# Two-layer conditioned transformer with mLSTM, Fourier, latent attention and routed experts

A Trainium2 kernel in Tile, and a series of changes to it. Each change is traced through the code, then its result is given.

Each of the two layers scales and shifts the 1024-row state `XT` by chunks of `mod`, runs mLSTM, Fourier and latent attention, projects the result back, and routes 512 tokens and, in layer 0 alone, also 256 context tokens to 16 experts. Matrix products that need fp32 accuracy split each operand into a float32r high part and a remainder, and `mm3` sums three products in PSUM. The modulation chunks come from `ada`, two half products collected in `arow` and then turned by `ada_end`; fillers spread these calls between other matmuls. Working tiles rotate through tag `s3`, PSUM tiles through `big` (3 slots) and `sm` (2 slots), and weights arrive by DMA in `arr`, `ring` and the `raw` pools. Tile places every semaphore, and a tile's slot is free once all accesses to the tile are done.

## The inputs

The reference program's inputs, by name, type and shape:

~~~text
x: float32 [1, 512, 1024]
c: float32 [1, 1024]
ctx: float32 [1, 256, 1024]
c_ctx: float32 [1024]
ada_w: float32 [2, 1024, 6144]
ada_b: float32 [2, 6144]
norm1_g: float32 [2, 1024]
norm2_g: float32 [2, 1024]
w_in: float32 [2, 1024, 1968]
m_conv_w: float32 [2, 3, 512]
m_conv_b: float32 [2, 512]
m_ib: float32 [2, 2, 4]
m_fb: float32 [2, 2, 4]
m_norm_g: float32 [2, 256]
a_qnorm_g: float32 [2, 384]
a_wq_up: float32 [2, 384, 768]
a_kvnorm_g: float32 [2, 256]
a_wkv_up: float32 [2, 256, 1024]
w_out: float32 [2, 1024, 1024]
router_w: float32 [2, 1024, 16]
e_w_gate: float32 [2, 16, 1024, 1024]
e_w_up: float32 [2, 16, 1024, 1024]
e_w_down: float32 [2, 16, 1024, 1024]
final_g: float32 [1024]
~~~

## The kernel

This version passes the check below. Parts that the changes do not touch are left out, as marked.

~~~python
import math
from contextlib import ExitStack
import numpy as np
import concourse.bass as bass
import concourse.tile as tile
from concourse import mybir
F = mybir.dt.float32
R = mybir.dt.float32r
U32 = mybir.dt.uint32
AF = mybir.ActivationFunctionType
OP = mybir.AluOpType
AX = mybir.AxisListType
L = 2
D = 1024
TX = 512
TC = 256
T = TX + TC
NT = T // 128
KD = D // 128
NE = 16
CAPX = 64
CAPC = 32
CAP = CAPX + CAPC
SEGS = ((0, TX), (TX, TC))
EPS = 1e-6
BIG = 1e30
ACTS = "natural_log_exp_and_others"
V_ADAB, V_N1, V_N2, V_CW, V_CB, V_QN, V_KVN, V_MN = 0, 48, 56, 64, 76, 80, 83, 85
V_IB, V_FB, V_LAYER = 87, 88, 89
V_FG = L * V_LAYER
V_C = V_FG + 8
NV = V_C + 16
MT_MISC, MT_QK, MT_CKV, MT_CQ, MT_O = 0, 1, 5, 7, 10
NMT = 12
# ... lines 35 to 95 left out
def _constants():
# ... lines 97 to 126 left out
    colid = np.tile(np.arange(64, dtype=f32), 8)
# ... lines 128 to 151 left out
def run(g):
    while True:
        try:
            next(g)
        except StopIteration as e:
            return e.value
# ... lines 158 to 170 left out
def weave(a, b, rate):
    due, done = 0, [False, False]
    def step(i, g):
        try:
            next(g)
        except StopIteration:
            done[i] = True
    while not all(done):
        if not done[0]:
            step(0, a)
        due = rate + due if not done[0] else 1
        while due >= 1 and not done[1]:
            step(1, b)
            due -= 1
XB = 2
RATE = (0.6, 0.8)
LATE = 3
LAG = 5
NADA = 8
LAST = NE - 2
PLACES = (["er"] * 4 + ["arr"] * 2 + ["ring"] * 2 + ["late"] * 4, ["er"] * 7 + ["arr"] * 2 + ["ring"] * 2 + ["late"] * 4)
class _Filler:
    def __init__(self, f, layer, j, h):
        self.f, self.layer, self.j, self.h = f, layer, j, h
    def __call__(self):
        self.f(self.layer, self.j, self.h)
class _Kernel:
    def __init__(self, es, tc, io, out):
# ... lines 199 to 203 left out
        self.ps = es.enter_context(tc.tile_pool(name="ps", bufs=2, space=bass.MemoryType.PSUM))
        self.dram = es.enter_context(tc.tile_pool(name="dram", bufs=1, space=bass.MemoryType.DRAM))
        nc.scalar.preload_act_table_set(ACTS)
        self.ring = self.pool("ring", 1)
        self.arr = sb.tile([128, 4, 1024], F, name="arr")
        self.narr = 0
        self.XT = {}
        self.vec = sb.tile([128, NV], F, name="vec")
        nc.sync.dma_start(self.vec, io["vec"])
        self.ident = sb.tile([128, 128], F, name="ident")
        nc.sync.dma_start(self.ident, io["ident"])
        self.sel = sb.tile([128, 668], F, name="sel")
        nc.sync.dma_start(self.sel, io["sel"])
        self.iota = sb.tile([128, 512], F, name="iota")
        self.ones = sb.tile([128, 128], F, name="ones")
        nc.vector.memset(self.ones, 1.0)
        self.first = sb.tile([128, 4], F, name="first")
# ... lines 221 to 223 left out
        self.mod = [[sb.tile([128, 4, 2], F, name=f"mod{l}_{j}") for j in range(12)] for l in range(L)]
        self.cs = sb.tile([128, KD, 32], F, name="cs")
# ... lines 226 to 228 left out
    def pool(self, name, bufs, **kw):
        return self.es.enter_context(self.tc.tile_pool(name=name, bufs=bufs, **kw))
    def big(self):
        return self.ps.tile([128, 1024], F, name="big", tag="big", bufs=3)
    def small(self):
        return self.ps.tile([128, 512], F, name="sm", tag="sm", bufs=2)
    def mm(self, out, a, b, start, stop):
        self.nc.tensor.matmul(out, a, b, start=start, stop=stop)
    def tr(self, out, in_):
        p = in_.shape[0]
        self.nc.tensor.transpose(out, in_, self.ident[:p, :p])
    def low(self, out, x, h, eng=None):
        (eng or self.nc.vector).tensor_tensor(out=out, in0=x, in1=h.bitcast(F), op=OP.subtract)
    def copy(self, out, x):
        self.nc.scalar.activation(out, x, AF.Copy)
    def vslice(self, l, off, n=1):
        b = l * V_LAYER + off
        return self.vec[:, b:b + n]
    def newton(self, r, v, t):
        nc = self.nc
        nc.vector.scalar_tensor_tensor(t, r, -0.5, r, op0=OP.mult, op1=OP.mult)
        nc.vector.tensor_tensor(out=t, in0=t, in1=v, op=OP.mult)
        nc.vector.scalar_tensor_tensor(r, t, 1.5, r, op0=OP.add, op1=OP.mult)
    def rstd(self, r, v, t):
        nc = self.nc
        nc.scalar.activation(t, v, AF.Ln)
        nc.scalar.activation(r, t, AF.Exp, scale=-0.5)
        self.newton(r, v, t)
    def log_sigmoid(self, out, x):
        nc = self.nc
        nc.scalar.activation(out, x, AF.Abs)
        nc.scalar.activation(out, out, AF.Exp, scale=-1.0)
        nc.scalar.activation(out, out, AF.Ln, bias=1.0)
        nc.vector.scalar_tensor_tensor(out, x, 0.0, out, op0=OP.min, op1=OP.subtract)
    def place(self, i, dt=F):
        return self.sb.tile([128, XB, T], dt, name=f"X{i}", tag=f"X{i}", bufs=1)
    def load_x(self, i, src, w=slice(0, T)):
        x = self.place(i)
        for k in range(XB):
            self.XT[i * XB + k] = x[:, k]
            self.nc.sync.dma_start(x[:, k, w], src[i * XB + k, :, w])
    def scratch(self):
        self.nscr += 1
        return self.ring.tile([128, 1024], R, name="scr", tag=("wH", "wL")[self.nscr % 2], bufs=2)[:, 0:T].bitcast(F)
    def slot(self, dt=F, name="s3"):
        return self.s3.tile([128, self.slotw], dt, name=name, tag="s3", bufs=self.nslot)
    def square(self, m, x, w):
        nc = self.nc
        sq = self.slot()
        nc.scalar.activation(sq[:, w], x[:, w], AF.Square)
        s = self.sq if m else []
        if len(s) > 1:
            nc.gpsimd.tensor_tensor(out=s[0][:, w], in0=s[0][:, w], in1=s[1][:, w], op=OP.add)
        self.sq = s[0:1] + [sq]
    def rstd_cols(self, nt, dim):
# ... lines 284 to 293 left out
        else:
            row = self.sb.tile([128, 128], F, name="row", tag="arow", bufs=2)
# ... lines 296 to 298 left out
        c = self.sb.tile([128, 3, NT], F, name="rc", tag="rc", bufs=2)
# ... lines 300 to 302 left out
        return r
    def sum_rows(self, x, w, nt, first, last, scratch):
        sq = scratch()
        self.nc.scalar.activation(sq[:, w], x[:, w], AF.Square)
        self.add_rows(sq, w, nt, first, last)
    def add_rows(self, sq, w, nt, first, last):
        n = 32 * nt
        for g in range(4):
            lo, hi = max(w.start, g * n), min(w.stop, g * n + n)
            if lo < hi:
                self.mm(self.sums[32 * g:32 * g + 32, lo - g * n:hi - g * n], self.ones[:, 0:32], sq[:, lo:hi], first and lo == g * n, last and hi == g * n + n)
    def rstd_rows(self, nt, dim):
        nc = self.nc
        n = 32 * nt
        c = self.sb.tile([128, 3, 32 * NT], F, name="rr", tag="rr", bufs=1)
        v, u, r = (c[:, i, 0:n] for i in range(3))
        nc.vector.tensor_scalar(v, self.sums[:, 0:n], 1.0 / dim, EPS, op0=OP.mult, op1=OP.add)
        self.rstd(r, v, u)
        yield
        out = self.big()
        for g in range(4):
            for a, b in ((g * n, min(g * n + n, 512)), (max(g * n, 512), g * n + n)):
                if a < b:
                    self.mm(out[:, a:b], self.first[:, g:g + 1].to_broadcast([128, 128]), r[:, a - g * n:b - g * n], True, True)
        return out
    def halves(self, x, w, name="hl"):
        h, lo = self.slot(R, name + "H"), self.slot(R, name + "L")
        self.copy(h[:, w], x[:, w])
        self.low(lo[:, w], x[:, w], h[:, w])
        return h, lo
    def piece(self, src):
        raw = self.arr[:, self.narr % 4, 0:src.shape[1]]
        self.narr += 1
        self.nc.sync.dma_start(raw, src)
        return raw
    def split(self, raw, eng=None, pool=None):
        n = raw.shape[1]
        h, lo = ((pool or self.ring).tile([128, 1024], R, name=t, tag=t, bufs=2) for t in ("wH", "wL"))
        self.copy(h[:, :n], raw)
        self.low(lo[:, :n], raw, h[:, :n], eng)
        return h[:, :n], lo[:, :n]
    def fill(self, n=1):
        for _ in range(n):
            if self.fillers:
                self.fillers.pop(0)()
    def mm3(self, ps, w, h, segs, ks, last=None):
        (wh, wl), (hh, hl) = w, h
        last = ks[-1] if last is None else last
        for i in range(len(ks) + LATE):
            if i < len(ks):
                k = ks[i]
                for a, n in segs:
                    self.mm(ps[:, a:a + n], wh(k), hh(k, a, n), k == 0, False)
                    self.mm(ps[:, a:a + n], wh(k), hl(k, a, n), False, False)
            if i >= LATE:
                k = ks[i - LATE]
                for a, n in segs:
                    self.mm(ps[:, a:a + n], wl(k), hh(k, a, n), False, k == last)
    def conditioning(self):
        nc = self.nc
        c = self.vec[:, V_C:V_C + 16].rearrange("p (k s) -> p k s", s=2)
        nc.vector.memset(self.cs.rearrange("p a b -> p (a b)"), 0.0)
        cs = self.cs[:, :, 0:2]
        nc.scalar.activation(cs, c, AF.Exp, scale=-1.0)
        nc.vector.tensor_scalar(cs, cs, 1.0, None, op0=OP.add)
        nc.vector.reciprocal(cs, cs)
        nc.vector.tensor_tensor(out=cs, in0=cs, in1=c, op=OP.mult)
    def ada(self, l, j, h, pool=None, raw=None):
        nc = self.nc
        self.ada_end()
        src = self.io["ada"][l, j, h]
        if pool:
            raw = pool.tile([128, 2048], F, name="raw", tag="raw", bufs=4)
            nc.sync.dma_start(raw, src)
            raw = [raw[:, 0:1024], raw[:, 1024:2048]]
        elif not raw:
            raw = [self.piece(src[:, i * 1024:(i + 1) * 1024]) for i in range(2)]
        ps = self.small()
        for k in range(4):
            for g in range(4):
                self.mm(ps[32 * g:32 * g + 32, 0:128], self.cs[:, 4 * h + k, :], raw[k // 2][:, k % 2 * 512 + g * 128:k % 2 * 512 + (g + 1) * 128], k == 0, k == 3)
        if h == 0:
            self.arow = self.sb.tile([128, 128], F, name="arow", tag="arow", bufs=2)
            self.copy(self.arow, ps[:, 0:128])
        else:
            nc.vector.tensor_tensor(out=self.arow, in0=self.arow, in1=ps[:, 0:128], op=OP.add)
            self.ended = l, j
    def ada_end(self):
        if not self.ended:
            return
        (l, j), self.ended = self.ended, None
        pt = self.small()[:, 0:8]
        self.mm(pt, self.arow, self.sel[:, 0:8], True, True)
        bias = self.vslice(l, V_ADAB + 4 * j, 4).unsqueeze(2).to_broadcast([128, 4, 2])
        self.nc.vector.tensor_tensor(out=self.mod[l][j], in0=pt.rearrange("p (b s) -> p b s", s=2), in1=bias, op=OP.add)
        if j % 6 // 2 == 1:
            self.gain(l, j // 6, j % 2)
    def md(self, l, b, s):
        return self.mod[l][b // 4][:, b % 4, s:s + 1]
    def gain(self, l, which, p):
        nc = self.nc
        x = self.mod[l][2 + 6 * which + p]
        g = self.vslice(l, (V_N2 if which else V_N1) + 4 * p, 4)
        nc.vector.tensor_scalar(x, x, 1.0, None, op0=OP.add)
        nc.vector.tensor_tensor(out=x, in0=x, in1=g.unsqueeze(2).to_broadcast([128, 4, 2]), op=OP.mult)
    def attention(self, l):
        nc, io, tc = self.nc, self.io, self.tc
        ctxout = l < L - 1
        segs = SEGS if ctxout else SEGS[:1]
        hi = T if ctxout else TX
        nt = NT if ctxout else 4
        w = slice(0, hi)
        full = slice(0, T)
        with ExitStack() as es:
            P = lambda name, bufs=1, **kw: es.enter_context(tc.tile_pool(name=f"{name}{l}", bufs=bufs, **kw))
            if l == 0:
                home = io["xt"]
                for i in range(KD // XB):
                    self.load_x(i, home)
                self.conditioning()
                self.sums = self.small()
                for k in range(KD):
                    self.sum_rows(self.XT[k], slice(0, T), NT, k == 0, k == KD - 1, self.scratch)
            else:
                home = self.dram.tile([KD, 128, T], F, name=f"home{l}")
                for k in range(KD):
                    nc.sync.dma_start(home[k], self.XT[k])
            if l == 1:
                self.fillers = [_Filler(self.ada, 1, j, h) for j in range(4 + NADA // 2, 12) for h in range(2)]
            ess = es.enter_context(ExitStack())
            self.s3 = ess.enter_context(tc.tile_pool(name=f"s3{l}", bufs=1))
            self.nslot, self.slotw = 34, T
            if l == 0:
                self.fillers = [_Filler(self.ada, a, j, h) for a in range(L) for j in (range(4, 12) if a == 0 else range(4)) for h in range(2)]
            hH, hL = [], []
            r = run(self.rstd_rows(NT, D))
            t1 = {}
            def scale(i):
                for k in range(i * XB, i * XB + XB):
                    t1[k] = self.slot(name="t1")
                    for s, (a, n) in enumerate(SEGS):
                        nc.vector.scalar_tensor_tensor(t1[k][:, a:a + n], self.XT[k][:, a:a + n], self.md(l, 8 + k, s), r[:, a:a + n], op0=OP.mult, op1=OP.mult)
            def norm(i):
                ks = range(i * XB, i * XB + XB)
                for k in ks:
                    hH.append(self.slot(R, "hH"))
                    for s, (a, n) in enumerate(SEGS):
                        nc.scalar.activation(hH[k][:, a:a + n], t1[k][:, a:a + n], AF.Identity, bias=self.md(l, k, s))
                x = self.place(i, R)
                for k in ks:
                    hL.append(x[:, k - ks[0]])
                    for s, (a, n) in enumerate(SEGS):
                        nc.vector.scalar_tensor_tensor(hL[k][:, a:a + n], t1[k][:, a:a + n], self.md(l, k, s), hH[k][:, a:a + n].bitcast(F), op0=OP.add, op1=OP.subtract)
            hh = (lambda k, a, n: hH[k][:, a:a + n], lambda k, a, n: hL[k][:, a:a + n])
            def weights(mt):
                raw = self.piece(io["win"][l, mt // 2][:, 1024 * (mt % 2):1024 * (mt % 2) + 1024])
                return [(lambda x: lambda k: x[:, k * 128:(k + 1) * 128])(x) for x in self.split(raw, nc.gpsimd)]
            def group(mt, sg):
                ws = weights(mt)
                self.fill()
                ps = self.big()
                self.mm3(ps, ws, hh, sg, list(range(KD)))
                return ps
            begun = {}
            def begin():
                for mt in (MT_MISC, MT_QK):
                    begun[mt] = self.big(), weights(mt)
            with tc.tile_pool(name=f"ada{l}", bufs=1, side="right") as ap:
                def product(mt, i):
                    ps, ws = begun[mt]
                    self.mm3(ps, ws, hh, SEGS if mt == MT_MISC else segs, range(i * XB, i * XB + XB), KD - 1)
                if l == 0:
                    for h in range(2):
                        self.ada(0, 2, h, ap)
                    self.ada_end()
                    scale(0)
                    scale(1)
                    self.ada(0, 0, 0, ap)
                    begin()
                    self.ada(0, 0, 1, ap)
                    self.ada_end()
                    norm(0)
                    for h in range(2):
                        self.ada(0, 3, h, ap)
                    product(MT_MISC, 0)
                    self.ada_end()
                    norm(1)
                    scale(2)
# ... lines 491 to 508 left out
            mp = esr.enter_context(tc.tile_pool(name=f"mp{l}", bufs=1, side="right"))
            masks = mp.tile([128, 2, 128], F, name="masks")
# ... lines 511 to 552 left out
            va = mp.tile([128, NT, 4, 65], F, name="va")
            nc.gpsimd.memset(va, 1.0)
            y = [None] * 8
            def rest():
                def ckv(m):
                    ps = group(MT_CKV + m, SEGS)
                    ckvT.append(self.slot(name="ckvT"))
                    self.copy(ckvT[m], ps[:, 0:T])
                def cq(m):
                    ps = group(MT_CQ + m, segs)
                    cqT.append(self.slot(name="cqT"))
                    self.copy(cqT[m][:, w], ps[:, w])
                def gate(m):
                    ps = group(MT_O + m, segs)
                    self.log_sigmoid(so[m][:, w], ps[:, w])
                    nc.scalar.activation(so[m][:, w], so[m][:, w], AF.Exp)
                def do(f, m):
                    return lambda: f(m)
                for m in range(2):
                    ckv(m)
                    yield
                nkv = yield from mixed(self.latents(l, ckvT, V_KVN, full, 256), [do(cq, 0), do(cq, 1), do(cq, 2)])
                fH = [self.slot(R, "fH").rearrange("p (t c) -> p t c", c=256) for _ in range(2)]
                fL = [self.slot(R, "fL").rearrange("p (t c) -> p t c", c=256) for _ in range(2)]
                def putf(t, ps):
                    self.copy(fH[t // 3][:, t % 3], ps)
                    self.low(fL[t // 3][:, t % 3], ps, fH[t // 3][:, t % 3])
                tm = tokmajor(0, nt, putf)
                nq = yield from mixed(self.latents(l, cqT, V_QN, w, 384), [do(gate, 0), do(gate, 1)] + [lambda: next(tm, None)] * 2)
                yield from tm
                self.lat = nq, nkv, self.rotary_keys(krr)
                yield
                yield from self.values(l, nkv)
                yield from self.fourier(l, fH, fL, y, segs, lambda: self.mlstm_end(l, mp, so, y, nt, w))
# ... lines 587 to 589 left out
            ckvT, cqT = [], []
            def chain():
                yield from self.mlstm_rows(l, mp, gi, gf)
                yield from self.mlstm(l, mp, qk, va, masks, nt)
            weave(chain(), rest(), RATE[l])
            esr.close()
            self.mla(l, y, segs, w, nt, home)
            while self.fillers and self.fillers[0].layer == l:
                self.fill()
            self.ada_end()
            P = lambda name, **kw: self.em.enter_context(tc.tile_pool(name=f"{name}{l}", bufs=1, **kw))
            self.npre = 0
            if ctxout:
                self.er, self.mo = P("er", side="right"), P("mo", side="right")
                for k, t in enumerate(y):
                    y[k] = self.halves(t, w, "y")
                early = []
            else:
                self.mo = P("mo", side="right")
                yp = es.enter_context(ExitStack())
                pool = yp.enter_context(tc.tile_pool(name="yp", bufs=1, side="right"))
                for k, t in enumerate(y):
                    if k % 2 == 0:
                        place = pool.tile([128, 4, TX], R, name="yHL", tag="raw", bufs=4)
                    h, lo = (place[:, k % 2 * 2 + i] for i in range(2))
                    self.copy(h, t[:, w])
                    self.low(lo, t[:, w], h)
                    y[k] = h, lo
                ess.close()
                self.er = P("er")
                self.s3 = es.enter_context(tc.tile_pool(name="s3b", bufs=1))
                self.nslot, self.slotw = 16, TX
                early = list(range(self.places[l].index("arr")))
            self.route_begin(l, segs)
            self.xg = []
            def start(m):
                if m < len(early):
                    self.prefetch(l)
                if m == KD - 1:
                    while self.npre < self.places[l].index("late"):
                        self.prefetch(l)
            def done(m):
                self.square(m, self.XT[m], w)
                self.route_block(l, m, segs)
            self.out_proj(l, y, segs, start, done)
            if not ctxout:
                yp.close()
                self.ring2, self.rw = P("ring2", side="right"), P("rw", side="right")
            self.route_end(l, segs)
    def out_proj(self, l, y, segs, loaded, done):
        hl = [lambda k, a, n, i=i: y[k][i][:, a:a + n] for i in range(2)]
        for m in range(KD):
            raw = self.piece(self.io["wout"][l, m // 2][:, m % 2 * 1024:m % 2 * 1024 + 1024])
            ws = [(lambda x: lambda k: x[:, k * 128:(k + 1) * 128])(x) for x in self.split(raw, self.nc.gpsimd)]
            loaded(m)
            ps = self.big()
            self.mm3(ps, ws, hl, segs, list(range(KD)))
            for s, (a, n) in enumerate(segs):
                x = self.XT[m][:, a:a + n]
                self.nc.vector.scalar_tensor_tensor(x, ps[:, a:a + n], self.md(l, 16 + m, s), x, op0=OP.mult, op1=OP.add)
            done(m)
    def mlstm_rows(self, l, mp, gi, gf):
# ... lines 652 to 654 left out
        cmask = rw("cmask")
        nc.sync.dma_start(cmask, self.io["cmask"])
        ch = lambda t: t.rearrange("p (c s) -> p c s", s=128)
        nc.vector.tensor_scalar(gf, gf, self.vec[0:40, l * V_LAYER + V_FB:l * V_LAYER + V_FB + 1], None, op0=OP.add)
# ... lines 659 to 663 left out
        M = rw("M")
        m = mp.tile([40, 8], F, name="m")
# ... lines 666 to 671 left out
        G = [self.slot(name=f"G{d}") for d in range(2)]
# ... lines 673 to 675 left out
        def put(dst, q, src, scale=None):
            o = dst[0][q:q + 8, :]
            q2 = q if dst[1] is not dst[0] else 32
            for x, y in ((o[:, TX:T], src[0:8, 0:TC]), (o[:, 0:TX], src[0:8, TC:T]), (dst[1][q2:q2 + 8, 0:T][:, ::-1], src[32:40, :])):
                if scale is None:
                    nc.vector.tensor_copy(x, y)
# ... lines 682 to 685 left out
        Md = self.dram.tile([8, T], F, name=f"Md{l}")
        nc.sync.dma_start(Md[0:4, :], Mt[0:4, :])
        nc.sync.dma_start(Md[4:8, :], Mt[36:40, :])
        put(G, 0, gi)
# ... lines 690 to 702 left out
        ar = mp.tile([40, 8], F, name="ar")
# ... lines 704 to 708 left out
        ast = mp.tile([128, 4, 8], F, name="ast")
        nc.vector.tensor_copy(ast[:, :, 0:NT], ps[:, 0:32].rearrange("p (a b) -> p a b", b=8)[:, :, 0:NT])
        GT = mp.tile([128, NT, 2, 4, 4], F, name="GT")
# ... lines 712 to 719 left out
    def mlstm(self, l, mp, qk, va, masks, nt):
# ... lines 721 to 724 left out
        C = mp.tile([128, 2, NT, 2, 130], F, name="C")
        nc.gpsimd.memset(C.rearrange("p a b c d -> p (a b c d)"), 0.0)
        for j in range(NT - 1):
            for d in range(2):
                t = order[d][j]
                kw = mp.tile([128, 4, 64], F, name="kw", tag="kw", bufs=3)
# ... lines 731 to 746 left out
        for t in range(nt):
            sl = slice(t * 128, (t + 1) * 128)
            S = self.big()
# ... lines 750 to 753 left out
            for d in range(2):
                j = order[d].index(t)
                mb = mp.tile([128, 4, 128], F, name="mb", tag="mb", bufs=2)
# ... lines 757 to 759 left out
                E = mp.tile([128, 512], F, name="E", tag="E", bufs=2)
# ... lines 761 to 771 left out
                nm = mp.tile([128, 4, 65], F, name="nm", tag="nm", bufs=2)
                nc.vector.tensor_tensor(out=nm, in0=v4(ps[:, 512:772]), in1=col(t, d, 1).unsqueeze(2).to_broadcast([128, 4, 65]), op=OP.mult)
                nc.vector.tensor_tensor(out=nm, in0=nm, in1=v4(ps[:, 0:260]), op=OP.add)
                dn = mp.tile([128, 4], F, name="dn", tag="dn", bufs=2)
# ... lines 776 to 786 left out
    def mlstm_end(self, l, mp, so, y, nt, w):
        nc, hs = self.nc, self.hs
        ss = mp.tile([128, 3, NT * 4], F, name="ss")
        for t in range(nt):
            sq = mp.tile([128, 4, 64], F, name="sq", tag="kw", bufs=3)
# ... lines 792 to 852 left out
    def latents(self, l, src, off, w, dim):
# ... lines 854 to 857 left out
        self.sums = self.small()
        for k, s in enumerate(sq):
            self.add_rows(s, w, w.stop // 128, k == 0, k == len(sq) - 1)
        r = yield from self.rstd_rows(w.stop // 128, dim)
        yield
        out = []
        for i, x in enumerate(src):
            self.nc.vector.scalar_tensor_tensor(x[:, w], x[:, w], self.vslice(l, off + i), r[:, w], op0=OP.mult, op1=OP.mult)
            out.append(self.halves(x, w, "n"))
        yield
        return out
    def rotary_keys(self, krr):
        nc = self.nc
        rk = self.slot(name="rk")
        nc.sync.dma_start(rk[64:128, :], self.io["rope"][64:128, 0:T])
        nc.vector.tensor_tensor(out=krr[64:128, :], in0=krr[64:128, :], in1=rk[64:128, :], op=OP.mult)
        ps = self.big()
# ... lines 875 to 883 left out
    def values(self, l, nkv):
        wh, wl = self.split(self.piece(self.io["wkv"][l][:, 0:1024]))
        self.vHL = [self.place(i, R).rearrange("p h (t e) -> p h t e", e=128) for i in range(KD // XB)]
        for t in range(NT):
# ... lines 888 to 894 left out
            v = ps.rearrange("p (h e) -> p h e", e=64)
            for i, x in enumerate(self.vHL):
                u = v[:, i * XB:i * XB + XB]
                self.copy(x[:, :, t, 0:64], u)
                self.low(x[:, :, t, 64:128], u, x[:, :, t, 0:64])
            yield
    def mla(self, l, y, segs, w, nt, home):
        nc, io, tc = self.nc, self.io, self.tc
        scale = 96.0 ** -0.5
        nq, nkv, kr = self.lat
        with tc.tile_pool(name=f"ma{l}", bufs=1, side="right") as wp:
            rope = wp.tile([128, 2, T], F, name="rope")
            nc.sync.dma_start(rope.rearrange("p a b -> p (a b)"), io["rope"])
            vHL = self.vHL
            wkH, wkL = (x.rearrange("p (a k c) -> p a k c", a=4, k=2) for x in self.split(self.piece(io["wkv"][l][:, 1024:2048]), nc.gpsimd))
            ready, wq, yr, pts = {}, {}, {}, {}
            kr.append((self.slot(R, "kh"), self.slot(R, "kl")))
            for i in range(2):
                nc.gpsimd.tensor_copy(kr[2][i][0:64, :], kr[1][i][0:64, :].bitcast(F))
            def prep(hd):
                p, h = hd // 2, hd % 2
                if h == 0:
# ... lines 917 to 919 left out
                    for i in range(2):
# ... lines 921 to 924 left out
                        self.low(kl[own, :], ps[own, 0:T], kh[own, :])
                    wq[1] = self.split(self.piece(io["wq"][l, p // 2][:, p % 2 * 768:p % 2 * 768 + 768]), nc.gpsimd)
                    yr[p] = self.slot(name="yr")
                qh, ql = wq[1]
# ... lines 929 to 934 left out
            def keys(blk):
                return (0, SEGS) if blk < 2 else (TX, SEGS[1:])
            def scores(hd, blk, i):
                (kh, kl), q = ready[hd]
# ... lines 939 to 945 left out
                st = wp.tile([128, 4], F, name="st", tag="st", bufs=8)
# ... lines 947 to 953 left out
            def turn(hd, blk, i, pr):
                k0, _ = keys(blk)
                kn = (T - k0) // 128
                if i == 0:
                    pts[hd, blk] = [wp.tile([128, 6, 256], R, name="pt", tag="pt", bufs=4) for _ in range(2)]
# ... lines 959 to 966 left out
            def values(hd, blk):
# ... lines 968 to 976 left out
                hv = wp.tile([64, 256], F, name="hv", tag="hv", bufs=2)
                self.copy(hv, ps[64:128, :])
                nc.vector.tensor_tensor(out=yr[p][64 * h:64 * h + 64, blk * 256:blk * 256 + 256], in0=ps[0:64, :], in1=hv, op=OP.add)
            units = [(hd, blk, i) for hd in range(8) for blk in range(nt // 2) for i in range(2)]
            probs = {}
            prep(0)
            for n in range(len(units) + LAG + 2):
                if n < len(units):
                    u = units[n]
                    probs[n] = scores(*u)
                    if u[1:] == (0, 1) and u[0] < 7:
                        prep(u[0] + 1)
                m = n - LAG
                if 0 <= m < len(units):
                    turn(*units[m], probs.pop(m))
                m = n - LAG - 2
                if 0 <= m < len(units) and units[m][2] == 1:
                    values(*units[m][:2])
                    if units[m][1] == nt // 2 - 1:
                        hd = units[m][0]
                        if hd % XB == XB - 1:
                            self.load_x(hd // XB, home, w)
                if n % 3 == 0:
                    self.fill()
            y[4:8] = [yr[p] for p in range(4)]
    def route_begin(self, l, segs):
        nc, mo = self.nc, self.mo
        wr = self.slot(name="wr")[:, 0:KD * NE].rearrange("p (k e) -> p k e", k=KD)
        nc.sync.dma_start(wr.rearrange("p k e -> p (k e)"), self.io["wr"][:, l * KD * NE:(l + 1) * KD * NE])
        ws = self.slot(name="ws")[:, 0:256].rearrange("p (k s e) -> p k s e", k=KD, s=2)
        wg = self.slot(name="wg")[:, 0:512].rearrange("p (k s e) -> p k s e", k=KD, s=2)
        nc.gpsimd.memset(wg, 0.0)
        for p in range(KD // 4):
            for s in range(len(segs)):
                q = slice(4 * p, 4 * p + 4)
                for o, j in ((ws[:, q, s, :], 6), (wg[:, q, s, 0:NE], 8)):
                    nc.vector.tensor_tensor(out=o, in0=wr[:, q, :], in1=self.mod[l][j + p][:, :, s:s + 1].to_broadcast([128, 4, NE]), op=OP.mult)
        self.wg, self.lsh = wg, []
        for s in range(len(segs)):
            ps = self.small()
            for k in range(KD):
                self.mm(ps[:, 0:NE], self.ones, ws[:, k, s, :], k == 0, k == KD - 1)
            self.lsh.append(mo.tile([128, NE], F, name=f"lsh{s}"))
            self.copy(self.lsh[s], ps[:, 0:NE])
    def route_block(self, l, m, segs):
        x = self.slot(name="xg")
        for s, (a, n) in enumerate(segs):
            self.nc.scalar.activation(x[:, a:a + n], self.XT[m][:, a:a + n], AF.Copy, scale=self.md(l, 32 + m, s))
        self.xg.append(x)
        if m % 4 == 3:
            if m == 3:
                self.lps = self.big()
            for g in range(4):
                k = m - 3 + g
                for s, (a, n) in enumerate(segs):
                    self.mm(self.lps[32 * g:32 * g + 32, a:a + n], self.wg[:, k, s, :], self.XT[k][:, a:a + n], m == 3, m == KD - 1)
    def route_end(self, l, segs):
        nc, mo = self.nc, self.mo
        ctxout = len(segs) > 1
        nt = (segs[-1][0] + segs[-1][1]) // 128
        w = slice(0, 128 * nt)
# ... lines 1038 to 1044 left out
        sm = mo.tile([128, 3, NT], F, name="sm")
        af = mo.tile([128, NT, NE], F, name="af")
        bc = lambda x: x.unsqueeze(2).to_broadcast([128, nt, NE])
        nc.vector.tensor_tensor(out=af[:, 0:nt], in0=lv, in1=bc(r), op=OP.mult)
        for s, (a, n) in enumerate(segs):
            t = slice(a // 128, (a + n) // 128)
            nc.vector.tensor_tensor(out=af[:, t], in0=af[:, t], in1=self.lsh[s].unsqueeze(1).to_broadcast([128, n // 128, NE]), op=OP.add)
        nc.vector.tensor_reduce(out=sm[:, 0, 0:nt], in_=af[:, 0:nt], axis=AX.X, op=OP.max)
        nc.vector.tensor_tensor(out=af[:, 0:nt], in0=af[:, 0:nt], in1=bc(sm[:, 0, 0:nt]), op=OP.subtract)
        nc.scalar.activation(af[:, 0:nt], af[:, 0:nt], AF.Exp)
        nc.vector.tensor_reduce(out=sm[:, 1, 0:nt], in_=af[:, 0:nt], axis=AX.X, op=OP.add)
        nc.vector.reciprocal(sm[:, 2, 0:nt], sm[:, 1, 0:nt])
        afp = mo.tile([128, 2, 96], F, name="afp")
        nc.gpsimd.memset(afp, -1.0)
        for u in range(2):
            av = afp[:, u, 0:16 * nt].rearrange("p (q e) -> p q e", e=32)[:, :, 0:NE]
            nc.vector.tensor_tensor(out=av, in0=af[:, u:nt:2], in1=sm[:, 2, u:nt:2].unsqueeze(2).to_broadcast([128, nt // 2, NE]), op=OP.mult)
        ps = self.small()
        for u in range(2):
            self.tr(ps[0:96, u * 128:(u + 1) * 128], afp[:, u, :])
        A = self.slot(name="A")[0:96, 0:512].rearrange("p (a b) -> p a b", b=256)
        nc.vector.tensor_copy(A[:, 0], ps[0:96, 0:256])
        self.hd, self.rows = None, []
        if ctxout:
            self.hd = self.dram.tile([nt * 128, D], F, name=f"hd{l}")
        for t in range(nt):
# ... lines 1071 to 1074 left out
            if not ctxout:
                n = 256 if t < 2 else 512
                row = self.rw.tile([128, D], F, name=f"row{t}") if t >= 2 else None
                parts = [self.XT[4 * t + i][:, TX:T] if t < 2 else row[:, n * i:n * i + n] for i in range(D // n)]
                for i, h in enumerate(parts):
                    nc.scalar.activation(h, ps[:, n * i:n * i + n], AF.Copy, scale=r[:, t:t + 1])
                self.rows.append([h[:, c:c + 128] for h in parts for c in range(0, n, 128)])
            for i in range(2 if ctxout else 0):
                h = self.slot(name="ht")[:, 0:512]
                nc.scalar.activation(h, ps[:, 512 * i:512 * i + 512], AF.Copy, scale=r[:, t:t + 1])
                nc.sync.dma_start(self.hd[sl, 512 * i:512 * i + 512], h)
        if not ctxout:
            while self.npre < len(self.places[l]):
                self.prefetch(l)
        val = mo.tile([96, CAPX], F, name="val")
        idx = mo.tile([96, CAPX], U32, name="idx")
        for j in range(CAPX // 8):
            c = slice(8 * j, 8 * j + 8)
            row = A[:, j % 2]
            nc.vector.max(out=val[:, c], in_=row)
            if j < CAPX // 8 - 1:
                nc.vector.match_replace(out=A[:, (j + 1) % 2], in_to_replace=val[:, c], in_values=row, imm_value=-1.0)
            nc.vector.max_index(out=idx[:, c], in_max=val[:, c], in_values=row)
        fx = mo.tile([96, CAPX], F, name="fx")
        nc.vector.tensor_copy(fx, idx)
        mv = mo.tile([NE, 4, CAPX], F, name="mv")
# ... lines 1101 to 1107 left out
        gw = mo.tile([128, 3, NE], F, name="gw")
        gx = mo.tile([CAP, NE], U32, name="gx") if ctxout else None
        ix = mo.tile([128, NE // 2], F, name="ix")
        ic = mo.tile([128, NE // 4], F, name="ic")
        self.routed = gw, gx, ix, ic, fx
        def slots():
            ps = self.small()
            self.tr(ps[0:64, 0:96], val)
            self.tr(ps[0:64, 96:192], fx)
            if ctxout:
                nc.vector.tensor_copy(gx[0:64, :], ps[0:64, 96:112])
                nc.vector.tensor_scalar(gx[64:96, :], ps[0:32, 160:176], float(TX), None, op0=OP.add)
            for q in range(2):
                nc.vector.tensor_copy(ix[64 * q:64 * q + 64, :], ps[0:64, 96 + q:112:2])
            if ctxout:
                for q in range(4):
                    nc.vector.tensor_copy(ic[32 * q:32 * q + 32, :], ps[0:32, 160 + q:176:4])
            for q in range(4):
                for b, src in enumerate((ps[0:32, 0:16], ps[32:64, 0:16], ps[0:32, 64:80])[:3 if ctxout else 2]):
                    self.copy(gw[32 * q:32 * q + 32, b, :], src)
        self.slots = slots
    def prefetch(self, l):
        i = self.npre
        self.npre += 1
        wn, e, k, nk = self.plan[i]
        places = self.places[l]
        s = places[i % len(places)] if wn != "ada" else "er"
        if s == "ring":
            raws = [self.ring.tile([128, 1024], F, name=t, tag=t, bufs=2) for t in ("wH", "wL")]
        elif s == "arr":
            j = 2 * (i % len(places) - places.index("arr"))
            raws = [self.arr[:, j:j + 2].rearrange("p a b -> p (a b)")]
        else:
            pool = self.er if s == "er" else self.ring2
            raws = [pool.tile([128, 2048], F, name="raw", tag="raw", bufs=places.count(s))]
        per = nk // len(raws)
        blocks = []
        for j, raw in enumerate(raws):
            if s == "late" and i < len(places) and l == 0:
                self.nc.gpsimd.tensor_copy(raw[0:1, 0:1], self.rows0[0:1, 0:1])
            n = raw.shape[1]
            self.nc.sync.dma_start(raw, self.io[wn][l + (wn == "ada"), e, k][:, j * n:(j + 1) * n])
            v = raw.rearrange("p (k n) -> p k n", k=per)
            blocks += [v[:, i] for i in range(per)]
        self.raws.append(blocks)
    def moe(self, l):
# ... lines 1154 to 1162 left out
        with ExitStack() as es:
            P = lambda name, **kw: es.enter_context(tc.tile_pool(name=f"{name}{l}", bufs=1, **kw))
# ... lines 1165 to 1168 left out
            def gather(e):
                xe = ep.tile([128, D], F, name="xe", tag="xe", bufs=2)
                nc.gpsimd.indirect_dma_start(out=xe[0:cap, :], out_offset=None, in_=hd[:, :], in_offset=bass.IndirectOffsetOnAxis(ap=gx[0:cap, e:e + 1], axis=0))
                return xe
            def mark(e):
# ... lines 1174 to 1176 left out
                hot = ep.tile([128, 4, 128], F, name="hot", tag="hot", bufs=1)
                nc.vector.tensor_tensor(out=hot, in0=ps.unsqueeze(1).to_broadcast([128, 4, 128]), in1=self.sel[:, 664:668].unsqueeze(2).to_broadcast([128, 4, 128]), op=OP.is_equal)
                return hot
            def pick(e, hot):
                x = ep.tile([128, KD, 128], F, name="x", tag="x", bufs=2)
# ... lines 1182 to 1190 left out
            def turnx(src):
                x = ep.tile([128, KD, cap], F, name="x", tag="x", bufs=2)
# ... lines 1193 to 1198 left out
            def turnh(sg):
                h = ep.tile([128, nb, 2, 128], F, name="h", tag="h", bufs=2)
# ... lines 1201 to 1220 left out
            def hidden(pg, pu, last):
                sg = ep.tile([128, 256 * nb], F, name="sg", tag="sg", bufs=2)[:, 0:256 * nb]
# ... lines 1223 to 1246 left out
            tiles = lambda s: [ep.tile([128, D], R, name=f"y{s}", tag=f"y{s}{i}", bufs=2 if s == 0 else 1) for i in range(2)]
            def rows(e):
                for s, b0, n, per in kinds:
                    if e % per == 0:
                        yt[s] = tiles(s)
            def weigh(e, ps):
                rows(e)
                n = 256 * nb
                yf = ep.tile([128, 256 * nb], F, name="yf", tag="yf", bufs=1)[:, 0:n]
                qs = [ep.tile([128, 256 * nb], R, name="yq", tag="yq", bufs=1)[:, 0:n], yf.bitcast(R)]
# ... lines 1257 to 1267 left out
            def onehot(s, c, p):
                n = SEGS[s][1]
                sel = ep.tile([128, 512], R, name="oh", tag="oh", bufs=2 if ctxout else 1)[0:p, 0:n]
                nc.vector.tensor_scalar(sel, self.iota[0:p, 0:n], (ix, ic)[s][0:p, c:c + 1], None, op0=OP.is_equal)
                return sel
            def collect(e, ps):
                weigh(e, ps)
                for s, _, _, per in reversed(kinds):
                    if e % per == per - 1:
                        sel, g = onehot(s, e // per, 128), 512 // SEGS[s][1]
                        pend.extend([lambda ps, m=m, s=s, y=yt[s], sel=sel, g=g: scatter(s, y, sel, range(m, m + g), ps) for m in range(0, KD, g)])
            slots, marks, parts, early = {}, {}, {}, []
            def last_slots():
                for e in range(LAST, NE):
                    slots[e] = ep.tile([128, 3], F, name=f"slots{e}")
# ... lines 1283 to 1286 left out
            def last_marks():
                for e in range(LAST, NE):
                    parts[e] = tiles(0)
                    t = ep.tile([128, D], R, name="xe", tag="xe", bufs=2) if ctxout else ep.tile([128, KD, 128], R, name="x", tag="x", bufs=2).rearrange("p a b -> p (a b)")
# ... lines 1291 to 1295 left out
            def gated(e, ps, n, at=0):
                h, lo = (x[:, at:at + n * nb] for x in parts[e])
                yf = ep.tile([128, 256 * nb], F, name="yf", tag="yf", bufs=1)[:, 0:n * nb]
# ... lines 1299 to 1318 left out
            def scratch():
                places[0] += 1
                if places[0] % 2:
                    if not ctxout:
                        return ep.tile([128, 4, 128], F, name="hot", tag="hot", bufs=1).rearrange("p a b -> p (a b)")
                    return ep.tile([128, KD, cap], F, name="x", tag="x", bufs=2).rearrange("p a b -> p (a b)")
                return ep.tile([128, 256 * nb], F, name="sg", tag="sg", bufs=2)
# ... lines 1326 to 1336 left out
            def collect_last(x):
# ... lines 1338 to 1346 left out
                def latent(i):
                    ps = [self.big() for _ in range(2)]
                    at = {2 * q + i: ps[q // 2][:, 512 * (q % 2):512 * (q % 2) + 512] for q in range(4)}
                    terms(at, list(at), (0, 1))
                    for m in at:
                        add(0, m, at[m], sums)
# ... lines 1353 to 1359 left out
                def flush():
                    while sums:
                        sums.pop(0)()
                def ada(n):
                    for _ in range(n):
                        if self.raws:
                            raw = self.raws.pop(0)
                            _, j, h, _ = self.plan[self.made]
                            self.made += 1
                            self.ada(l + 1, j, h, raw=raw)
                            if self.npre < len(self.plan):
                                self.prefetch(l)
# ... lines 1372 to 1391 left out
            if ctxout:
                self.slots()
                self.rows0 = gather(0)
                shift = ep.tile([128, KD, cap], F, name="shift")
# ... lines 1396 to 1432 left out
    def finish(self):
        nc, tc = self.nc, self.tc
        w = slice(0, TX)
        with tc.tile_pool(name="fin", bufs=1) as fp:
# ... lines 1437 to 1443 left out
            for t in range(TX // 128):
# ... lines 1445 to 1448 left out
                y = fp.tile([128, D], F, name="y", tag="y", bufs=4)
# ... lines 1450 to 1469 left out
def kernel(**inputs):
# ... lines 1471 to 1474 left out
    io = {k: nc.dram_tensor(f"in_{k}", a.shape, F, kind="ExternalInput").ap() for k, a in arrays.items()}
    out = nc.dram_tensor("out_y", (TX, D), F, kind="ExternalOutput").ap()
# ... lines 1477 to 1482 left out
~~~

## The check

Each version is built for the chip and then run in the instruction-level simulator with its race detector on. The run must end, and the outputs must be finite and agree with the reference within bounds. A version can fail by a data race (a PSUM bank conflict among them), a semaphore race, a deadlock, NaN or inf, wrong values, a read of memory that it has not written, or a refusal by the build. The simulator fills memory that was never written with NaN and refuses most reads of bytes that still belong to an earlier tile. Tile gives a tile its slot at its first write; tiles of one tag take their slots in the order in which the code first writes them, while other ready work may be reordered; a deadlock over slots is found when the kernel is built.

## Change 1, to the kernel above

~~~diff
--- before.py
+++ after.py
@@ -378,15 +378,21 @@
         elif not raw:
             raw = [self.piece(src[:, i * 1024:(i + 1) * 1024]) for i in range(2)]
         ps = self.small()
+        n = 4 // len(raw)
         for k in range(4):
             for g in range(4):
-                self.mm(ps[32 * g:32 * g + 32, 0:128], self.cs[:, 4 * h + k, :], raw[k // 2][:, k % 2 * 512 + g * 128:k % 2 * 512 + (g + 1) * 128], k == 0, k == 3)
+                self.mm(ps[32 * g:32 * g + 32, 0:128], self.cs[:, 4 * h + k, :], raw[k // n][:, k % n * 512 + g * 128:k % n * 512 + (g + 1) * 128], k == 0, k == 3)
         if h == 0:
             self.arow = self.sb.tile([128, 128], F, name="arow", tag="arow", bufs=2)
             self.copy(self.arow, ps[:, 0:128])
         else:
             nc.vector.tensor_tensor(out=self.arow, in0=self.arow, in1=ps[:, 0:128], op=OP.add)
             self.ended = l, j
+    def ada_load(self, l, j, h):
+        raw = [self.slot(name="aw")[:, 0:512] for _ in range(4)]
+        for i, x in enumerate(raw):
+            self.nc.sync.dma_start(x, self.io["ada"][l, j, h][:, 512 * i:512 * i + 512])
+        return l, j, h, raw
     def ada_end(self):
         if not self.ended:
             return
@@ -428,7 +434,7 @@
                 for k in range(KD):
                     nc.sync.dma_start(home[k], self.XT[k])
             if l == 1:
-                self.fillers = [_Filler(self.ada, 1, j, h) for j in range(4 + NADA // 2, 12) for h in range(2)]
+                self.fillers = [_Filler(self.ada, 1, j, h) for j in range(4 + NADA // 2, 10) for h in range(2)]
             ess = es.enter_context(ExitStack())
             self.s3 = ess.enter_context(tc.tile_pool(name=f"s3{l}", bufs=1))
             self.nslot, self.slotw = 34, T
@@ -593,7 +599,8 @@
                 yield from self.mlstm(l, mp, qk, va, masks, nt)
             weave(chain(), rest(), RATE[l])
             esr.close()
-            self.mla(l, y, segs, w, nt, home)
+            held = []
+            self.mla(l, y, segs, w, nt, home, lambda: held.extend(self.ada_load(l, 10, h) for h in range(0 if ctxout else 2)))
             while self.fillers and self.fillers[0].layer == l:
                 self.fill()
             self.ada_end()
@@ -604,8 +611,12 @@
                 for k, t in enumerate(y):
                     y[k] = self.halves(t, w, "y")
                 early = []
+                self.route_begin(l, segs)
             else:
                 self.mo = P("mo", side="right")
+                self.route_begin(l, segs)
+                for x in held:
+                    self.ada(*x[:3], raw=x[3])
                 yp = es.enter_context(ExitStack())
                 pool = yp.enter_context(tc.tile_pool(name="yp", bufs=1, side="right"))
                 for k, t in enumerate(y):
@@ -618,14 +629,15 @@
                 ess.close()
                 self.er = P("er")
                 self.s3 = es.enter_context(tc.tile_pool(name="s3b", bufs=1))
-                self.nslot, self.slotw = 16, TX
+                self.nslot, self.slotw = 20, TX
                 early = list(range(self.places[l].index("arr")))
-            self.route_begin(l, segs)
             self.xg = []
             def start(m):
                 if m < len(early):
                     self.prefetch(l)
                 if m == KD - 1:
+                    if not ctxout:
+                        self.held = [self.ada_load(l, 11, h) for h in range(2)]
                     while self.npre < self.places[l].index("late"):
                         self.prefetch(l)
             def done(m):
@@ -898,7 +910,7 @@
                 self.copy(x[:, :, t, 0:64], u)
                 self.low(x[:, :, t, 64:128], u, x[:, :, t, 0:64])
             yield
-    def mla(self, l, y, segs, w, nt, home):
+    def mla(self, l, y, segs, w, nt, home, last):
         nc, io, tc = self.nc, self.io, self.tc
         scale = 96.0 ** -0.5
         nq, nkv, kr = self.lat
@@ -998,13 +1010,16 @@
                             self.load_x(hd // XB, home, w)
                 if n % 3 == 0:
                     self.fill()
+                if n == len(units):
+                    last()
             y[4:8] = [yr[p] for p in range(4)]
     def route_begin(self, l, segs):
         nc, mo = self.nc, self.mo
         wr = self.slot(name="wr")[:, 0:KD * NE].rearrange("p (k e) -> p k e", k=KD)
         nc.sync.dma_start(wr.rearrange("p k e -> p (k e)"), self.io["wr"][:, l * KD * NE:(l + 1) * KD * NE])
         ws = self.slot(name="ws")[:, 0:256].rearrange("p (k s e) -> p k s e", k=KD, s=2)
-        wg = self.slot(name="wg")[:, 0:512].rearrange("p (k s e) -> p k s e", k=KD, s=2)
+        ns = len(segs)
+        wg = (self.slot(name="wg")[:, 0:512] if l == 0 else mo.tile([128, 256], F, name="wg")).rearrange("p (k s e) -> p k s e", k=KD, s=ns)
         nc.gpsimd.memset(wg, 0.0)
         for p in range(KD // 4):
             for s in range(len(segs)):
@@ -1054,7 +1069,7 @@
         nc.scalar.activation(af[:, 0:nt], af[:, 0:nt], AF.Exp)
         nc.vector.tensor_reduce(out=sm[:, 1, 0:nt], in_=af[:, 0:nt], axis=AX.X, op=OP.add)
         nc.vector.reciprocal(sm[:, 2, 0:nt], sm[:, 1, 0:nt])
-        afp = mo.tile([128, 2, 96], F, name="afp")
+        afp = self.slot(name="afp")[:, 0:192].rearrange("p (a b) -> p a b", b=96)
         nc.gpsimd.memset(afp, -1.0)
         for u in range(2):
             av = afp[:, u, 0:16 * nt].rearrange("p (q e) -> p q e", e=32)[:, :, 0:NE]
@@ -1086,6 +1101,10 @@
         if not ctxout:
             while self.npre < len(self.places[l]):
                 self.prefetch(l)
+        if not ctxout:
+            for x in self.held:
+                self.ada(*x[:3], raw=x[3])
+            self.ada_end()
         val = mo.tile([96, CAPX], F, name="val")
         idx = mo.tile([96, CAPX], U32, name="idx")
         for j in range(CAPX // 8):
~~~

The change defers layer 1's ada chunks 10 and 11 into s3 slots through `ada_load`, calls `route_begin` earlier, moves `wg` and `afp`, and gives s3b 20 slots. Two things are to be checked: whether `arow` for chunk 10 survives until `ada_end` reads it, and whether 20 slots let the `aw`, `sq`, `xg`, `afp` and `A` tiles be written without a circular wait.

`ada(1, 10, 1)` adds into `self.arow` and sets `self.ended = l, j` after `route_begin`. The `while self.fillers` loop and `self.ada_end()` have already closed chunk 9, and `out_proj`, `prefetch` and `route_block` neither call `ada` nor assign `self.arow`. The next `ada_end` stands at the head of `ada(1, 11, 0)` in `route_end`. Tag `arow` has `bufs=2`, so another tile of that tag would take the other slot. The sums stay intact until `self.mm(pt, self.arow, self.sel[:, 0:8], True, True)`. In between, `md` is read at `16 + m` and `32 + m`, which are chunks 4, 5, 8 and 9.

Chunk 10's `aw`, `wr` and `ws` lie in the 34-slot pool and `wg` in `mo`. In s3b, `start(7)` finds the squares of blocks 0 and 6 and seven `xg`: 9 slots. Eight `aw` make 17, the last square 18, the last `xg` 19. The add in `square` returns block 6's slot, leaving 18; `lg` makes 19 and `afp` at most 20, and `lg` and both squares are free before `A` is written. The transposes of `afp` therefore run with `aw` still held, and the `ada` calls behind them free `aw`.

Verdict: it passes the check.

Result: the version passed the check.

## Change 2, on top of change 1

~~~diff
--- before.py
+++ after.py
@@ -629,7 +629,7 @@
                 ess.close()
                 self.er = P("er")
                 self.s3 = es.enter_context(tc.tile_pool(name="s3b", bufs=1))
-                self.nslot, self.slotw = 20, TX
+                self.nslot, self.slotw = 16, TX
                 early = list(range(self.places[l].index("arr")))
             self.xg = []
             def start(m):
~~~

The change lowers the slot count of the layer 1 pool s3b from 20 to 16. Two things are to be checked: whether `sq` and `xg` of the last `out_proj` block can get slots while the eight `aw` tiles are held, and whether the `ada` calls in `route_end` that release `aw` can run without first needing a tile that waits for such a slot.

`out_proj` writes s3b in the order sq0, xg0, up to sq6, xg6, then eight `aw` in `start(7)`, then sq7 and xg7. Ahead of `aw` the pool holds sq0, sq6 and seven `xg`, 9 of 16, and seven `aw` fill it. The add of sq6 into sq0 reads nothing of block 7, so it can run and return a slot, which the eighth `aw` takes. Now 8 + 7 + 1 = 16 slots are held, and the `AF.Square` write of sq7 waits. No `xg` leaves: `route_end` forms four rows of `D` columns in the 3 slots of `big`, and each row needs xg7, which follows sq7.

`aw` is read by `self.ada(*x[:3], raw=x[3])`. That call takes its PSUM tiles from `self.small()`, tag `sm`. Earlier in code order of that tag stands the `ps` first written by `self.tr(ps[0:96, u * 128:(u + 1) * 128], afp[:, u, :])`, and `afp` is an s3 tile behind sq7. So sq7 waits for `aw`, `aw` for its turn in `sm`, that turn for `afp`, and `afp` for sq7.

Verdict: it deadlocks.

Result: the version deadlocked.

~~~text
DeadlockException: Deadlock detected!
Tile raw_16048 (needed by I-16049, InstDMACopy from kernel.py::1168) is waiting for a slot of tag 'raw' (without tag= or offset=, a tile's tag is its name) of pool 'er1' (bufs=7); all of that tag's slots are held by raw_15459, raw_15496, raw_15533, raw_15571, raw_15614, raw_15652, raw_15690.
Tile s3_15780 (needed by I-15781, InstActivation from kernel.py::278) is waiting for a slot of tag 's3' (without tag= or offset=, a tile's tag is its name) of pool 's3b' (bufs=16); all of that tag's slots are held by aw_15728, aw_15729, aw_15730, aw_15731, aw_15736, aw_15737, aw_15738, aw_15739, s3_15487, xg_15489, xg_15526, xg_15564, xg_15602, xg_15645, xg_15683, xg_15721.
[cut]
~~~

## Change 3, on top of change 1

~~~diff
--- before.py
+++ after.py
@@ -439,7 +439,7 @@
             self.s3 = ess.enter_context(tc.tile_pool(name=f"s3{l}", bufs=1))
             self.nslot, self.slotw = 34, T
             if l == 0:
-                self.fillers = [_Filler(self.ada, a, j, h) for a in range(L) for j in (range(4, 12) if a == 0 else range(4)) for h in range(2)]
+                self.fillers = [_Filler(self.ada, a, j, h) for a in range(L) for j in (range(4, 10) if a == 0 else range(4)) for h in range(2)]
             hH, hL = [], []
             r = run(self.rstd_rows(NT, D))
             t1 = {}
@@ -644,7 +644,9 @@
                 self.square(m, self.XT[m], w)
                 self.route_block(l, m, segs)
             self.out_proj(l, y, segs, start, done)
-            if not ctxout:
+            if ctxout:
+                self.held = [self.ada_load(l, j, h) for j in (10, 11) for h in range(2)]
+            else:
                 yp.close()
                 self.ring2, self.rw = P("ring2", side="right"), P("rw", side="right")
             self.route_end(l, segs)
@@ -1101,10 +1103,9 @@
         if not ctxout:
             while self.npre < len(self.places[l]):
                 self.prefetch(l)
-        if not ctxout:
-            for x in self.held:
-                self.ada(*x[:3], raw=x[3])
-            self.ada_end()
+        for x in self.held:
+            self.ada(*x[:3], raw=x[3])
+        self.ada_end()
         val = mo.tile([96, CAPX], F, name="val")
         idx = mo.tile([96, CAPX], U32, name="idx")
         for j in range(CAPX // 8):
~~~

The change takes layer 0's ada chunks 10 and 11 out of the fillers, loads them into sixteen s3 slots after `out_proj`, and computes them in `route_end`. Two things are to be checked: whether no half-finished filler pair still needs `self.arow` when the held `ada` calls begin, and whether the 34 slots admit sixteen `aw` tiles beside `xg`, `sq`, `afp`, `A` and `ht`.

Layer 0's filler list now holds chunks 4 to 9 of layer 0 and 0 to 3 of layer 1, two halves each: 20 calls. `ckv(m)` fills twice through `group`. In `mla` there are 8 * 3 * 2 = 48 units, so `n` runs from 0 to 54 and `if n % 3 == 0:` fills 19 times. Those 21 calls alone empty the list, whose last entry is half 1 of layer 1's chunk 3. `self.ada_end()` in `attention` then reads that `arow`, so no half pair is open when `ada(0, 10, 0)` takes a new one. Until then `md` and `route_begin` use only chunks 0 to 9.

Sixteen `aw` follow the last `xg` in tag `s3`. The sixteen `y` halves are released by `mm3` of block 7, which precedes `aw` and needs none of it. Beside `aw` stay eight `xg`, two squares and, at worst, `wg`: 27. `lg`, `afp` and `A` leave it at 29 of 34 at most. Five slots remain for the twelve `ht`, each freed by its own DMA into `self.hd`. The `afp` transposes can therefore run, after which the held `ada` calls release `aw`.

Verdict: it passes the check.

Result: the version passed the check.

## Change 4, on top of change 1

~~~diff
--- before.py
+++ after.py
@@ -629,8 +629,9 @@
                 ess.close()
                 self.er = P("er")
                 self.s3 = es.enter_context(tc.tile_pool(name="s3b", bufs=1))
-                self.nslot, self.slotw = 20, TX
+                self.nslot, self.slotw = 16, TX
                 early = list(range(self.places[l].index("arr")))
+            self.route_begin(l, segs)
             self.xg = []
             def start(m):
                 if m < len(early):
~~~

The change adds a second `route_begin` call after the layer branches and lowers s3b from 20 slots to 16. Two things are to be checked: whether the second `wg` and `lsh` tiles can take the single `mo` buffers of the first, and whether 16 slots let `sq` and `xg` of the last block be written while the eight `aw` tiles await `route_end`.

In layer 1 the first `route_begin` writes `wg` and `lsh0` in `mo`, and no line reads them before the second call replaces `self.wg` and `self.lsh`. Their only accesses are that call's own, so both single buffers are released. The second call reads `mod` chunks 6 to 9, which `ada` for chunk 10 does not touch, and writes the same values. Its `wr` and `ws` leave s3b after its matmuls. This place holds.

At `start(7)` s3b holds the squares of blocks 0 and 6 and seven `xg`: 9 of 16. Seven `aw` fill it; the add of block 6's square into the first returns one slot to the eighth `aw`. With 8 `aw`, 7 `xg` and 1 square, the last `AF.Square` has no slot. The `xg` wait for `route_end`, whose rows also need the last `xg`, behind that square. The `aw` wait for `ada`, whose `self.small()` tiles follow in `sm` the `ps` that `self.tr` writes from `afp`. `afp` is an s3 tile behind the square that is waiting, so the circle is closed.

Verdict: it deadlocks.

Result: the version deadlocked.

~~~text
DeadlockException: Deadlock detected!
Tile raw_16103 (needed by I-16104, InstDMACopy from kernel.py::1169) is waiting for a slot of tag 'raw' (without tag= or offset=, a tile's tag is its name) of pool 'er1' (bufs=7); all of that tag's slots are held by raw_15514, raw_15551, raw_15588, raw_15626, raw_15669, raw_15707, raw_15745.
Tile s3_15835 (needed by I-15836, InstActivation from kernel.py::278) is waiting for a slot of tag 's3' (without tag= or offset=, a tile's tag is its name) of pool 's3b' (bufs=16); all of that tag's slots are held by aw_15783, aw_15784, aw_15785, aw_15786, aw_15791, aw_15792, aw_15793, aw_15794, s3_15542, xg_15544, xg_15581, xg_15619, xg_15657, xg_15700, xg_15738, xg_15776.
[cut]
~~~

## Change 5, on top of change 3

~~~diff
--- before.py
+++ after.py
@@ -629,8 +629,9 @@
                 ess.close()
                 self.er = P("er")
                 self.s3 = es.enter_context(tc.tile_pool(name="s3b", bufs=1))
-                self.nslot, self.slotw = 20, TX
+                self.nslot, self.slotw = 16, TX
                 early = list(range(self.places[l].index("arr")))
+            self.route_begin(l, segs)
             self.xg = []
             def start(m):
                 if m < len(early):
~~~

The change calls `route_begin` again after the branches in both layers and reduces layer 1's s3b from 20 slots to 16. Two things are to be checked: whether layer 1's held `aw` tiles leave slots for the last `sq` and `xg` before `route_end` reads them, and whether the repeated `wg` and `lsh` writes can reuse the first call's buffers and leave the values that routing needs.

In layer 1 `start(7)` sets `self.held` to two halves of chunk 11, four `aw` each. Before them s3b holds sq0, sq6 and xg0 to xg6, because the second call's `wr` and `ws` are already released: 9 of 16. Seven `aw` take the rest, and the eighth takes sq6's slot once the add into sq0 has run. Sixteen slots are then held by 8 `aw`, 7 `xg` and sq0, while sq7 needs one. The reader of `aw` is `self.ada(*x[:3], raw=x[3])`; its `sm` tiles come after the `ps` filled by `self.tr` from `afp`, and `afp` comes after sq7 in tag `s3`. The `xg` are kept for rows that also need xg7, again after sq7. Each waits for the other.

The repeated `route_begin` is not at fault. Nothing reads the first `wg` or `lsh`, so their buffers come free, and `mod` chunks 6 to 9 are unchanged between the calls. In layer 0 the repeated `wr`, `ws` and `wg` have 34 slots. The build stops on layer 1's sq7.

Verdict: it deadlocks.

Result: the version deadlocked.

~~~text
DeadlockException: Deadlock detected!
Tile raw_16127 (needed by I-16128, InstDMACopy from kernel.py::1170) is waiting for a slot of tag 'raw' (without tag= or offset=, a tile's tag is its name) of pool 'er1' (bufs=7); all of that tag's slots are held by raw_15538, raw_15575, raw_15612, raw_15650, raw_15693, raw_15731, raw_15769.
Tile s3_15859 (needed by I-15860, InstActivation from kernel.py::278) is waiting for a slot of tag 's3' (without tag= or offset=, a tile's tag is its name) of pool 's3b' (bufs=16); all of that tag's slots are held by aw_15807, aw_15808, aw_15809, aw_15810, aw_15815, aw_15816, aw_15817, aw_15818, s3_15566, xg_15568, xg_15605, xg_15643, xg_15681, xg_15724, xg_15762, xg_15800.
[cut]
~~~
